# A change to a kernel

A Trainium2 kernel in raw Bass. Each change is traced through the code before it is run; then its result is given, and at the end why.

## The inputs

From the reference program:

~~~python
D_MODEL = 1024
BATCH = 1
SEQ = 512
DEPTH = 1
MIX_WIDTH = D_MODEL
DA_HEADS = 4
DA_QK_DIM = 64
DA_V_DIM = 2 * DA_QK_DIM
DA_WIDTH = DA_HEADS * DA_V_DIM
RET_HEADS = 4
RET_QK_DIM = 64
RET_V_DIM = 2 * RET_QK_DIM
RET_WIDTH = RET_HEADS * RET_V_DIM
Q_BLOCK = 128
RET_CHUNK = 128
EPS = 1e-6
DA_Q_COLS = DA_HEADS * 2 * DA_QK_DIM
DA_K_COLS = DA_HEADS * 2 * DA_QK_DIM
DA_V_COLS = DA_WIDTH
DA_G_COLS = DA_WIDTH
RET_Q_COLS = RET_HEADS * RET_QK_DIM
RET_K_COLS = RET_HEADS * RET_QK_DIM
RET_V_COLS = RET_WIDTH
RET_G_COLS = RET_WIDTH
IN_WIDTH = DA_Q_COLS + DA_K_COLS + DA_V_COLS + DA_G_COLS + RET_Q_COLS + RET_K_COLS + RET_V_COLS + RET_G_COLS
CONV_WIDTH = D_MODEL
CONV_K = 3
N_Q_HEADS = 16
N_KV_HEADS = 4
HEAD_DIM = 64
ATTN_WIDTH = N_Q_HEADS * HEAD_DIM
KV_WIDTH = N_KV_HEADS * HEAD_DIM
WINDOW = 128
BLOCK = 128
N_BRANCHES = 2
NEG_INF = -1e30
IN_COLS = sum(IN_SIZES)
SPLIT_POINTS = tuple(int(c) for c in np.cumsum(IN_SIZES)[:-1])
_drawn_inputs = setup_inputs
def setup_inputs(seed=0):
    out = dict(first_inputs(seed))
    for name, value in second_inputs(seed + 1).items():
        if name != "x":
            out[name + "_2"] = value
    return out
def setup_inputs(seed=0):
    import zlib
    import numpy as np
    out = dict(_drawn_inputs(seed))
    spreads = {}
    factors = {'norm_w': 3.102,
     'q_norm_w': 8.0,
     'k_norm_w': 8.0,
     'lambda_q1': 64.0,
     'lambda_q2': 3.71,
     'lambda_k2': 5.695,
     'subln_w': 8.0,
     'q_norm_g_2': 39.417,
     'k_norm_g_2': 33.595,
     'sinks_2': 64.0,
     'gate_b_2': 64.0,
     'norm_g_2': 3.589}
    for name, (base, spread) in spreads.items():
        noise = np.random.default_rng([zlib.crc32(name.encode()), seed]).standard_normal(out[name].shape)
        drawn = base * np.exp(spread * noise) if base else spread * noise
        out[name] = __import__('jax').numpy.asarray(drawn.astype(out[name].dtype))
    for name, factor in factors.items():
        out[name] = (out[name] * factor).astype(out[name].dtype)
    return out
~~~

## The kernel

This version passes the check below. Parts that the changes do not touch are left out, as marked.

~~~python
from contextlib import ExitStack
import concourse.bass as bass
from concourse import mybir
F32 = mybir.dt.float32
F32R = mybir.dt.float32r
I32 = mybir.dt.int32
ALU = mybir.AluOpType
ACT = mybir.ActivationFunctionType
AXX = mybir.AxisListType.X
P = 128
S = 512
ST = S // P
D = 1024
KC = D // P
EPS = 1e-6
LAMBDA_INIT = 0.8 - 0.6
HD = 64
QK_SCALE = HD ** -0.5
DA_HEADS = 4
RET_HEADS = 4
KV_HEADS = 4
GROUP = 4
TAB = (2 * ST - 1) * P
CENTRE = (ST - 1) * P
BIG = 1e30
R_GATE = 3 * KC
R_KW = R_GATE + 2 * KC
ROWS = R_KW + 5
SLOTS = 4
RSQRT_SEED = 0x5F3759DF
NAT, TRA = "natural", "transposed"
(U_K, U_Q, U_V, U_RQK, U_RV, U_GA, U_GR, U_O0, U_O1, U_KV, U_Q20, U_Q21, U_Z0, U_Z1) = range(14)
U_CONV = 14
U_GATE_A = U_CONV + KC
U_GATE_B = U_GATE_A + KC // 2
U_OUT = U_GATE_B + KC // 2
UNITS = U_OUT + 2
PIECES = 4 * UNITS
CV, CB, CC, CZ, Q2, K2, Z2, G2 = 0, 1024, 2048, 3072, 4096, 5120, 5632, 6656
def unit_columns(u):
    if u < U_CONV:
        return [
            (NAT, [("w_in", 512)]), (NAT, [("w_in", 0)]), (NAT, [("w_in", 1024)]),
            (TRA, [("w_in", 2048 + P * j) for j in range(4)]), (NAT, [("w_in", 2560)]),
            (TRA, [("w_in", 1536 + P * j) for j in range(4)]), (TRA, [("w_in", 3072 + P * j) for j in range(4)]),
            (NAT, [("w_out", 0)]), (NAT, [("w_out", 512)]),
            (NAT, [("w_in_2", K2)]), (NAT, [("w_in_2", Q2)]), (NAT, [("w_in_2", Q2 + 512)]),
            (TRA, [("w_in_2", Z2 + P * j) for j in range(4)]),
            (TRA, [("w_in_2", Z2 + 512 + P * j) for j in range(4)])][u]
    if u < U_GATE_A:
        t = u - U_CONV
        return TRA, [("w_in_2", c + P * t) for c in (CV, CC, CB, CZ)]
    if u < U_OUT:
        t = 2 * ((u - U_GATE_A) % (KC // 2))
        gate, other = (G2, "w_conv_out_2") if u < U_GATE_B else (G2 + D, "w_attn_out_2")
        return TRA, [("w_in_2", gate + P * t), (other, P * t), ("w_in_2", gate + P * t + P), (other, P * t + P)]
    return NAT, [("w_out_2", 512 * (u - U_OUT))]
UNIT = [unit_columns(u) for u in range(UNITS)]
NATURAL_BEFORE = [sum(UNIT[v][0] == NAT for v in range(u)) for u in range(UNITS)]
def tile_number(u, j):
    return 8 + 4 * u + j + (8 if u >= U_KV else 0)
DA_STEPS = DA_HEADS * ST
WIN_STEPS = ST * KV_HEADS
DA_FIRST = 4 * U_RQK
WIN_FIRST = 4 * U_Z0 + 5
def steps_after(n, half):
    out = []
    if (n, half) == (4 * U_Q + 2, 1):
        out += [("KT", j) for j in range(4)]
    if (n, half) == (4 * U_V + 2, 1):
        out += [("QT", j) for j in range(4)]
    if (n, half) == (4 * U_Q20 + 2, 1):
        out += [("KT2", j) for j in range(4)]
    if (n, half) == (4 * U_Q21 + 2, 1):
        out += [("QT2", j) for j in range(4)]
    if (n, half) == (4 * U_Z0 + 2, 1):
        out += [("QT2", 4 + j) for j in range(4)]
    g = 2 * (n - DA_FIRST) + half
    if 3 <= g < DA_STEPS + 3:
        out.append(("AV", g - 3))
    if 2 <= g < DA_STEPS + 2:
        out.append(("TW", g - 2))
    if 0 <= g < DA_STEPS:
        out.append(("S", g))
    r = g - DA_STEPS - 1
    if 2 <= r < DA_STEPS + 2:
        out.append(("RA", r - 2))
    if 0 <= r < DA_STEPS:
        out.append(("RS", r))
    finals = {19: 0, 21: 1, 23: 2, 25: 3, 27: 4, 29: 5, 33: 6, 36: 7}
    if g in finals:
        out.append(("F", finals[g]))
    a = 2 * (n - WIN_FIRST) + half
    if 4 <= a < WIN_STEPS + 4:
        out.append(("F2", a - 4))
    if 0 <= a < WIN_STEPS:
        out.append(("S2", a))
    if 1 <= a < WIN_STEPS + 1:
        out.append(("TPa", a - 1))
    if 2 <= a < WIN_STEPS + 2:
        out.append(("AV2", a - 2))
    if 1 <= a < WIN_STEPS + 1:
        out.append(("TPb", a - 1))
    s = a - (WIN_STEPS + 5)
    if 0 <= s < 2 * KC and s % 2 == 0:
        out.append(("OS", s // 2))
    return out
STEPS = {(n, half): steps_after(n, half) for n in range(PIECES) for half in range(2)}
BANK_T_USERS = ("KT", "QT", "TW", "F", "KT2", "QT2", "TPa", "TPb", "F2")
T_USE = {}
for _n in range(PIECES):
    for _half in range(2):
        for _step in STEPS[(_n, _half)]:
            if _step[0] in BANK_T_USERS:
                T_USE[_step] = len(T_USE)
def tiles_done(n, half):
    u, q = divmod(n, 4)
    if UNIT[u][0] == TRA:
        return [(u, q)] if half == 1 else []
    return [(u, 2 * half), (u, 2 * half + 1)] if q == 3 else []
def build(nc, a):
    with ExitStack() as ctx:
        def sb(name, shape, dt=F32, stack=ctx):
            return stack.enter_context(nc.sbuf_tensor(name, shape, dt))
        def sem(name):
            return ctx.enter_context(nc.semaphore(name))
        w_raw = sb("w_raw", [P, SLOTS, D])
        w_hi = sb("w_hi", [P, SLOTS, D], F32R)
        w_lo = sb("w_lo", [P, SLOTS, D], F32R)
        xt_hi = sb("xt_hi", [P, KC, S], F32R)
        xt_lo = sb("xt_lo", [P, KC, S], F32R)
        ident = sb("ident", [P, P])
        mask = sb("mask", [P, 2 * P])
        rows = sb("rows", [ROWS, P]); cols = sb("cols", [P, ROWS])
        qws = sb("qws", [P, 1]); q2ws = sb("q2ws", [P, 1]); sub_s = sb("sub_s", [P, 1])
        lam_v = sb("lam_v", [P, 4, HD]); lam_s = sb("lam_s", [P, 2]); lam_e = sb("lam_e", [P, 2]); lam = sb("lam", [P, 1])
        lam_j = sb("lam_j", [P, HD])
        dec = sb("dec", [P, 8]); dec_a = sb("dec_a", [P, 8]); dec_e = sb("dec_e", [P, 8])
        dec_z = sb("dec_z", [P, 8]); dec_q = sb("dec_q", [P, 8]); dec_p = sb("dec_p", [P, 8])
        log_g = sb("log_g", [P, 8]); neg_log_b = sb("neg_log_b", [P, 4])
        sink = sb("sink", [P, 16]); neg_sink = sb("neg_sink", [P, 16])
        half_b = sb("half_b", [P, 16])
        ssq = sb("ssq", [P, 4]); ssq_half = sb("ssq_half", [P, 4, 2])
        rs_v = sb("rs_v", [P, 32]); rs_y = sb("rs_y", [P, 32]); rs_t = sb("rs_t", [P, 32])
        mx = sb("mx", [P, 2, 2]); neg_mx = sb("neg_mx", [P, 2, 2]); den = sb("den", [P, 2, 2])
        rec = sb("rec", [P, 2, 2]); lam_rec = sb("lam_rec", [P, 2, 1])
        mx2 = sb("mx2", [P, 4, 4]); neg_m2 = sb("neg_m2", [P, 4, 4]); sink_m = sb("sink_m", [P, 4, 4])
        den2 = sb("den2", [P, 4, 4]); sink_e = sb("sink_e", [P, 4, 4]); rec2 = sb("rec2", [P, 4, 4])
        conv_w = cols[:, 0:R_GATE].rearrange("p (k t) -> p k t", k=3)
# ... lines 150 to 190 left out
        pT = sb("pT", [P, 2, 2, 512], stack=two)
        o2n = sb("o2n", [P, 4, 256], stack=two)
        sq2 = sb("sq2", [P, S], stack=two)
        vt = sb("vt", [P, S], stack=two)
# ... lines 195 to 198 left out
        norm_2 = gT2[:, 0:2, :].rearrange("p c s -> p (c s)")
        stage2 = prob2[:].rearrange("p a b s -> p (a b s)").rearrange("p (t s) -> p t s", t=4)
        proj = ctx.enter_context(nc.psum_tensor("proj", [P, SLOTS, S], F32))
        score = ctx.enter_context(nc.psum_tensor("score", [P, 2, S], F32))
        bank_t = ctx.enter_context(nc.psum_tensor("bank_t", [P, S], F32))
        bank_o = ctx.enter_context(nc.psum_tensor("bank_o", [P, S], F32))
        x_landed = [sem(f"x_landed{s}") for s in range(ST)]
        x_again = sem("x_again")
        params = sem("params")
        rows_turned = sem("rows_turned")
        norm_1_landed = sem("norm_1_landed")
        norm_2_landed = sem("norm_2_landed")
        raw_landed = [sem(f"raw_landed{i}") for i in range(SLOTS)]
        slot_open = sem("slot_open")
        hi_done = sem("hi_done")
        w_split = sem("w_split")
        piece_done = sem("piece_done")
        natural_done = sem("natural_done")
        evacuated = [sem(f"evacuated{b}") for b in range(SLOTS)]
        xt_done = sem("xt_done")
        xt_hi_done = sem("xt_hi_done")
        setup = sem("setup")
        setup_mask = sem("setup_mask")
        diff_done = sem("diff_done")
        ssq_done = sem("ssq_done")
        xs_done = sem("xs_done")
        dec_abs = sem("dec_abs"); dec_exp = sem("dec_exp")
        lam_sum = sem("lam_sum"); lam_exp = sem("lam_exp")
        weights_ready = sem("weights_ready")
        sq_done = sem("sq_done"); sq_used = sem("sq_used")
        heads_done = sem("heads_done")
        t_done = sem("t_done"); t_free = sem("t_free")
        scores_done = sem("scores_done"); score_read = sem("score_read")
        neg_max = sem("neg_max"); exp_done = sem("exp_done"); weight_done = sem("weight_done")
        av_done = sem("av_done"); o_free = sem("o_free"); o_normed = sem("o_normed")
        decay_arg = sem("decay_arg"); decay_done = sem("decay_done")
        ret_scores = sem("ret_scores"); ret_weight = sem("ret_weight")
        th_done = sem("th_done"); mixed = sem("mixed")
        scores2 = sem("scores2"); score2_read = sem("score2_read"); neg_max2 = sem("neg_max2")
        exp2_done = sem("exp2_done"); av2_done = sem("av2_done"); o2_normed = sem("o2_normed")
        o2_split = sem("o2_split"); yc_done = sem("yc_done"); merged = sem("merged")
        cv_zero = sem("cv_zero")
        act_chain = sem("act_chain"); dve_chain = sem("dve_chain"); pool_chain = sem("pool_chain")
        out_written = sem("out_written")
        def wait_tile(eng, u, j):
            if UNIT[u][0] == NAT and j < 3:
                eng.wait_ge(natural_done, 3 * NATURAL_BEFORE[u] + j + 1)
            else:
                eng.wait_ge(piece_done, 4 * u + j + 1)
        def wait_evacuated(eng, u, j):
            eng.wait_ge(evacuated[j], tile_number(u, j) // 4 + 1)
        def bank(u, j):
            return proj[:, j, :]
        N_PARAMS = 18
        block = ctx.enter_context(nc.Block())
        @block.sync
        def _(sp):
            for s in range(ST):
                sp.dma_start(x_in[:, s, :], a["x"][0, s * P:(s + 1) * P, :]).then_inc(x_landed[s], 16)
            for n in range(PIECES):
                u, q = divmod(n, 4)
                kind, cols = UNIT[u]
                if n >= SLOTS:
                    sp.wait_ge(w_split, n - SLOTS + 1)
                if kind == NAT:
                    w, c = cols[0]
                    src = a[w][0, 256 * q:256 * q + 256, c:c + 512].rearrange("(k p) c -> p k c", p=P)
                    dst = w_raw[:, n % SLOTS, :].rearrange("p (k c) -> p k c", k=2)
                else:
                    w, c = cols[q]
                    src = a[w][0, :, c:c + P].rearrange("(k p) c -> p k c", p=P)
                    dst = w_raw[:, n % SLOTS, :].rearrange("p (k c) -> p k c", k=KC)
                sp.dma_start(dst, src).then_inc(raw_landed[n % SLOTS], 16)
            for h in range(2):
                for s in range(ST):
                    wait_evacuated(sp, U_OUT + h, s)
                    sp.dma_start(a["out"][0, s * P:(s + 1) * P, h * 512:(h + 1) * 512],
                                 x1[:, s, h * 512:(h + 1) * 512]).then_inc(out_written, 16)
            sp.wait_ge(out_written, 16 * 2 * ST)
        @block.gpsimd
        def _(pool):
            pool.memset(ident[:], 0.0).then_inc(pool_chain, 1)
            pool.wait_ge(pool_chain, 1)
            pool.affine_select(out=ident[:], in_=ident[:], compare_op=ALU.not_equal, fill=1.0, base=0,
                               pattern=[[-1, P]], channel_multiplier=1).then_inc(setup, 1)
            pool.iota(table[:, 0, :].bitcast(I32), pattern=[[1, TAB]], base=-CENTRE, channel_multiplier=-1).then_inc(setup, 1)
# ... lines 285 to 291 left out
            def split(n, slot):
                pool.tensor_scalar(w_hi[:, slot, :], w_raw[:, slot, :], 1.0, 1.0, ALU.mult, ALU.mult).then_inc(hi_done, 1)
                pool.wait_ge(hi_done, n + 1)
                pool.tensor_tensor(w_lo[:, slot, :], w_raw[:, slot, :], w_hi[:, slot, :].bitcast(F32),
                                   ALU.subtract).then_inc(w_split, 1)
# ... lines 297 to 306 left out
        def _(act):
# ... lines 308 to 320 left out
            def done(ins):
                chain[0] += 1
                ins.then_inc(act_chain, 1)
                act.wait_ge(act_chain, chain[0])
# ... lines 325 to 327 left out
            def take_xt(b):
                for i in range(8):
                    half, s = divmod(i, ST)
                    act.wait_ge(xt_done, 8 * b + i + 1)
                    act.activation(xt_hi[:, 4 * half:4 * half + 4, s * P:(s + 1) * P],
                                   proj[:, s, :].rearrange("p (k r) -> p k r", k=4), ACT.Copy).then_inc(xt_hi_done, 1)
# ... lines 334 to 339 left out
            def square(dst, src):
                if squares[0]:
                    act.wait_ge(sq_used, squares[0])
                act.activation(dst, src, ACT.Square).then_inc(sq_done, 1)
                squares[0] += 1
            last_tanh = ()
            for n in range(PIECES):
                for half in range(2):
                    for u, j in tiles_done(n, half):
# ... lines 349 to 353 left out
                        b = bank(u, j)
                        if u in (U_K, U_Q):
                            if u == U_Q:
                                act.wait_ge(t_done, T_USE[("KT", 3)] + 1)
                            act.activation(stage[:, j, :], b, ACT.Copy).then_inc(evacuated[j], 1)
                            wait_evacuated(act, u, j)
                            square(sq[:], stage[:, j, :])
                        elif u in (U_V, U_RV):
                            act.activation((va if u == U_V else vr)[:, j, :], b, ACT.Copy).then_inc(evacuated[j], 1)
                        elif u == U_RQK:
                            act.activation(rqkT[:, j, :], b, ACT.Copy, scale=1.0 if j < 2 else QK_SCALE).then_inc(evacuated[j], 1)
# ... lines 365 to 371 left out
                        elif u == U_KV:
# ... lines 373 to 375 left out
                            square(sq2[:, 0:256], stage2[:, j, 0:256])
                        elif u in (U_Q20, U_Q21):
                            if u == U_Q20:
                                act.wait_ge(heads_done, 8 + ST)
                            else:
                                act.wait_ge(t_done, T_USE[("QT2", 3)] + 1)
                            act.activation(stage2[:, j, :], b, ACT.Copy).then_inc(evacuated[j], 1)
                            wait_evacuated(act, u, j)
# ... lines 384 to 401 left out
                    for kind, m in STEPS[(n, half)]:
                        if kind in ("KT", "QT"):
                            if (kind, m) == ("KT", 0):
                                act.wait_ge(weights_ready, 1)
                            act.wait_ge(t_done, T_USE[(kind, m)] + 1)
                            act.activation((kT if kind == "KT" else qT)[:, m, :], bank_t[:], ACT.Copy,
                                           scale=(kw if kind == "KT" else qws[:])).then_inc(t_free, 1)
                        elif kind == "TW":
                            act.wait_ge(t_done, T_USE[(kind, m)] + 1)
                            if m >= 2:
                                act.wait_ge(av_done, m - 1)
                            act.activation(wT[:, m % 2, :], bank_t[:], ACT.Copy).then_inc(t_free, 1)
                        elif kind == "S":
                            act.wait_ge(neg_max, m + 1)
# ... lines 416 to 419 left out
                        elif kind in ("AV", "RA") and m % ST == ST - 1:
                            h = m // ST + (DA_HEADS if kind == "RA" else 0)
                            act.wait_ge(av_done, ST * h + ST)
                            if h >= 4:
                                act.wait_ge(t_done, T_USE[("F", h - 4)] + 1)
                            o = o_raw[:, h % 4, :, :].rearrange("p i v -> p (i v)")
                            act.activation(o, bank_o[:], ACT.Copy).then_inc(o_free, 1)
                            act.wait_ge(o_free, h + 1)
                            square(sq[:], o)
                        elif kind in ("KT2", "QT2"):
                            act.wait_ge(t_done, T_USE[(kind, m)] + 1)
                            act.activation((kT2 if kind == "KT2" else qT2)[:, m, :], bank_t[:], ACT.Copy,
                                           scale=(k2w if kind == "KT2" else q2ws[:])).then_inc(t_free, 1)
                        elif kind == "S2":
                            width = P if m < KV_HEADS else 2 * P
# ... lines 435 to 438 left out
                            act.activation(sink_e[:, m % 4, :], sink_m[:, m % 4, :], ACT.Exp).then_inc(exp2_done, 1)
                        elif kind == "TPa":
                            act.wait_ge(t_done, T_USE[(kind, m)] + 1)
                            if m >= 2:
                                act.wait_ge(av2_done, m - 1)
                            chunks = 1 if m < KV_HEADS else 2
                            act.activation(pT[:, m % 2, 0, :].rearrange("p (r x) -> p r x", r=2)[:, :, 0:chunks * P],
                                           bank_t[:].rearrange("p (r x) -> p r x", r=2)[:, :, 0:chunks * P],
                                           ACT.Copy).then_inc(t_free, 1)
                    g = 2 * (n - DA_FIRST) + half
                    if DA_STEPS - 1 <= g < DA_STEPS - 1 + 4 * RET_HEADS and (g - DA_STEPS + 1) % 4 == 0:
# ... lines 450 to 460 left out
        def _(dve):
            chain = [0]
            def done(ins):
                chain[0] += 1
                ins.then_inc(dve_chain, 1)
                dve.wait_ge(dve_chain, chain[0])
            def rsqrt(n, width):
                v, y, t = rs_v[:, 0:n], rs_y[:, 0:n], rs_t[:, 0:n]
                done(dve.tensor_scalar(v, v, 1.0 / width, EPS, ALU.mult, ALU.add))
                done(dve.tensor_scalar(t.bitcast(I32), v.bitcast(I32), 1, None, ALU.logical_shift_right))
                done(dve.tensor_scalar(y.bitcast(I32), t.bitcast(I32), -1.0, float(RSQRT_SEED), ALU.mult, ALU.add))
                for _ in range(3):
                    done(dve.scalar_tensor_tensor(out=t, in0=y, scalar=-0.5, in1=y, op0=ALU.mult, op1=ALU.mult))
                    done(dve.tensor_tensor(t, t, v, ALU.mult))
                    done(dve.scalar_tensor_tensor(out=y, in0=t, scalar=1.5, in1=y, op0=ALU.add, op1=ALU.mult))
            def take_xt_low(b):
                for i in range(8):
                    half, s = divmod(i, ST)
                    dve.wait_ge(xt_hi_done, 8 * b + i + 1)
                    dst = (slice(None), slice(4 * half, 4 * half + 4), slice(s * P, (s + 1) * P))
                    dve.tensor_tensor(xt_lo[dst], proj[:, s, :].rearrange("p (k r) -> p k r", k=4),
                                      xt_hi[dst].bitcast(F32), ALU.subtract).then_inc(evacuated[s], 1)
# ... lines 483 to 493 left out
            dve.wait_ge(rows_turned, 1)
            done(dve.tensor_copy(cols[:], bank_t[:, 0:ROWS]))
            done(dve.tensor_tensor_reduce(lam_j[:], lam_v[:, 0, :], lam_v[:, 2, :], 1.0, 0.0, ALU.mult, ALU.add, lam_s[:, 0:1]))
            dve.tensor_tensor_reduce(lam_j[:], lam_v[:, 1, :], lam_v[:, 3, :], 1.0, 0.0, ALU.mult, ALU.add,
# ... lines 498 to 512 left out
            done(dve.tensor_scalar(dec_p[:], dec_p[:], 2.0, None, ALU.mult))
            done(dve.scalar_tensor_tensor(out=log_g[:], in0=dec[:], scalar=0.0, in1=dec_p[:], op0=ALU.min, op1=ALU.subtract))
            done(dve.tensor_scalar(neg_log_b[:], log_g[:, 4:8], -1.0, None, ALU.mult))
            dve.wait_ge(lam_exp, 1)
# ... lines 517 to 520 left out
            def distance_table(h):
                slope = 2.0 ** (-8.0 * (h + 1) / DA_HEADS)
                done(dve.tensor_scalar(table[:, h % 2, :], diff[:], -slope, None, ALU.mult))
                done(dve.scalar_tensor_tensor(out=table[:, h % 2, :], in0=diff[:], scalar=slope, in1=table[:, h % 2, :],
                                              op0=ALU.mult, op1=ALU.max))
            def decay_exponent(h):
                done(dve.tensor_scalar(table[:, h % 2, :], diff[:], neg_log_b[:, h:h + 1], None, ALU.mult))
                dve.scalar_tensor_tensor(out=table[:, h % 2, :], in0=diff[:], scalar=log_g[:, h:h + 1], in1=table[:, h % 2, :],
                                         op0=ALU.mult, op1=ALU.min).then_inc(decay_arg, 1)
            distance_table(0)
            distance_table(1)
            sums = [0]
            def head_sums(dst, buf, heads):
                sums[0] += 1
                dve.wait_ge(sq_done, sums[0])
                dve.tensor_reduce(dst, buf.rearrange("p (h d) -> p h d", h=heads), AXX, ALU.add).then_inc(sq_used, 1)
            tanhs = [0]
            for n in range(PIECES):
                for half in range(2):
                    for u, j in tiles_done(n, half):
                        b = bank(u, j)
                        if u in (U_K, U_Q, U_KV, U_Q20, U_Q21):
                            heads = 4 if u == U_KV else 8
                            st, buf = (stage, sq) if u < U_KV else (stage2, sq2)
                            head_sums(rs_v[:, heads * j:heads * j + heads], buf[:, 0:heads * HD], heads)
                            if j == 3:
                                dve.wait_ge(sq_used, sums[0])
                                rsqrt(4 * heads, HD)
                                for s in range(ST):
# ... lines 550 to 556 left out
                                    else:
                                        dve.tensor_tensor(src, src, y.unsqueeze(2).broadcast_to([P, heads, HD]),
                                                          ALU.mult).then_inc(heads_done, 1)
                        elif u in (U_GA, U_GR, U_Z0, U_Z1):
                            tanhs[0] += 1
                            dve.wait_ge(th_done, tanhs[0])
                            dst = gT[:, 4 * (u - U_GA) + j, :] if u <= U_GR else gT2[:, 4 * (u - U_Z0) + j, :]
                            dve.scalar_tensor_tensor(out=dst, in0=(th if u <= U_GR else th2)[:], scalar=1.0, in1=b,
                                                     op0=ALU.add, op1=ALU.mult).then_inc(evacuated[j], 1)
# ... lines 566 to 623 left out
                    for kind, m in STEPS[(n, half)]:
                        if kind == "S":
# ... lines 626 to 628 left out
                            if m >= 2:
                                dve.wait_ge(t_done, T_USE[("TW", m - 2)] + 1)
                            for mp in range(2):
                                dve.tensor_tensor_reduce(prob[:, sl, mp, :], score[:, mp, :], table[:, h % 2, CENTRE - i * P:CENTRE - i * P + S],
# ... lines 633 to 645 left out
                        elif kind == "RS":
# ... lines 647 to 650 left out
                            if m < 2:
                                dve.wait_ge(t_done, T_USE[("TW", DA_STEPS - 2 + m)] + 1)
                            else:
                                dve.wait_ge(av_done, DA_STEPS + m - 1)
# ... lines 655 to 664 left out
                            o = o_raw[:, h % 4, :, :]
                            dve.tensor_tensor(o, o, rs_y[:, 0:ST].unsqueeze(2).broadcast_to([P, ST, P]), ALU.mult).then_inc(o_normed, 1)
                        elif kind == "F":
                            dve.wait_ge(t_done, T_USE[(kind, m)] + 1)
                            wait_evacuated(dve, U_GA + m // 4, m % 4)
                            dve.scalar_tensor_tensor(out=gT[:, m, :], in0=bank_t[:], scalar=sub_s[:, 0:1] if m < DA_HEADS else 0.5,
                                                     in1=gT[:, m, :], op0=ALU.mult, op1=ALU.mult).then_inc(t_free, 1)
                            dve.wait_ge(t_free, T_USE[(kind, m)] + 1)
                            done(dve.tensor_copy(mix_hi[:, m, :], gT[:, m, :]))
                            dve.tensor_tensor(mix_lo[:, m, :], gT[:, m, :], mix_hi[:, m, :].bitcast(F32), ALU.subtract).then_inc(mixed, 1)
                        elif kind == "S2":
                            i, j = divmod(m, KV_HEADS)
                            width = P if i == 0 else 2 * P
                            if m == 0:
                                dve.wait_ge(setup_mask, 1)
                            dve.wait_ge(scores2, m + 1)
                            if m >= 2:
                                dve.wait_ge(t_done, T_USE[("TPb", m - 2)] + 1)
                            for r in range(GROUP):
                                last = dve.tensor_tensor_reduce(
                                    prob2[:, m % 2, r, 0:width], score[:, r % 2, (r // 2) * 256:(r // 2) * 256 + width],
                                    mask[:, 2 * P - width:2 * P], 1.0, -3e38, ALU.subtract, ALU.max, mx2[:, m % 4, r:r + 1])
                            last.then_inc(score2_read, 1)
                            dve.wait_ge(score2_read, m + 1)
                            done(dve.scalar_tensor_tensor(out=neg_m2[:, m % 4, :], in0=mx2[:, m % 4, :], scalar=-1.0,
                                                          in1=neg_sink[:, 4 * j:4 * j + 4], op0=ALU.mult, op1=ALU.min))
                            dve.tensor_tensor(sink_m[:, m % 4, :], neg_m2[:, m % 4, :], sink[:, 4 * j:4 * j + 4], ALU.add).then_inc(neg_max2, 1)
                        elif kind == "TPb":
                            dve.wait_ge(t_done, T_USE[(kind, m)] + 1)
                            if m >= 2:
                                dve.wait_ge(av2_done, m - 1)
                            chunks = 1 if m < KV_HEADS else 2
                            dve.tensor_copy(pT[:, m % 2, 1, :].rearrange("p (r x) -> p r x", r=2)[:, :, 0:chunks * P],
                                            bank_t[:].rearrange("p (r x) -> p r x", r=2)[:, :, 0:chunks * P]).then_inc(t_free, 1)
                        elif kind == "AV2":
                            dve.wait_ge(exp2_done, m + 1)
                            done(dve.tensor_tensor(den2[:, m % 4, :], den2[:, m % 4, :], sink_e[:, m % 4, :], ALU.add))
                            done(dve.reciprocal(rec2[:, m % 4, :], den2[:, m % 4, :]))
                            dve.wait_ge(av2_done, m + 1)
                            if m >= 4:
                                dve.wait_ge(t_done, T_USE[("F2", m - 4)] + 1)
                            dve.tensor_tensor(o2n[:, m % 4, :].rearrange("p (r d) -> p r d", r=GROUP),
                                              bank_o[:, 0:256].rearrange("p (r d) -> p r d", r=GROUP),
                                              rec2[:, m % 4, :].unsqueeze(2).broadcast_to([P, GROUP, HD]), ALU.mult).then_inc(o2_normed, 1)
                        elif kind == "F2":
                            i, j = divmod(m, KV_HEADS)
                            dve.wait_ge(t_done, T_USE[(kind, m)] + 1)
                            for c in (2 * j, 2 * j + 1):
                                wait_evacuated(dve, U_Z0 + c // 4, c % 4)
                            g2 = gT2[:, 2 * j:2 * j + 2, i * P:(i + 1) * P]
                            dve.scalar_tensor_tensor(out=g2, in0=bank_t[:, 0:256].rearrange("p (c r) -> p c r", c=2), scalar=0.5,
                                                     in1=g2, op0=ALU.mult, op1=ALU.mult).then_inc(t_free, 1)
                        elif kind == "OS":
                            dve.wait_ge(t_free, T_USE[("F2", WIN_STEPS - 1)] + 1)
                            done(dve.tensor_copy(o2_hi[:, m, :], gT2[:, m, :]))
                            dve.tensor_tensor(o2_lo[:, m, :], gT2[:, m, :], o2_hi[:, m, :].bitcast(F32), ALU.subtract).then_inc(o2_split, 1)
        @block.tensor
        def _(pe):
            def products(out, left, right, first, last):
                pe.matmul(out, left[0], right[0], start=first, stop=False)
                pe.matmul(out, left[0], right[1], start=False, stop=False)
                return pe.matmul(out, left[1], right[0], start=False, stop=last)
            def transposes(step, sources, outs):
                if T_USE[step]:
                    pe.wait_ge(t_free, T_USE[step])
                for src, dst in zip(sources, outs):
                    last = pe.transpose(dst, src, ident[:])
                last.then_inc(t_done, 1)
            def row_transposes(b, xs):
                for i in range(8):
                    half, s = divmod(i, ST)
                    pe.wait_ge(xs_done, ST * b + s + 1)
                    use = half + (0 if b == 0 else tile_number(U_O1, s) // 4 + 1)
                    if use:
                        pe.wait_ge(evacuated[s], use)
                    for k in range(4):
                        c = 4 * half + k
                        last = pe.transpose(proj[:, s, k * P:(k + 1) * P], xs[:, s, c * P:(c + 1) * P], ident[:])
                    last.then_inc(xt_done, 1)
            def quarters(t):
                return [t[:, c * P:(c + 1) * P] for c in range(4)]
            def step(kind, m):
                if kind in ("KT", "QT"):
                    pe.wait_ge(heads_done, ST if kind == "KT" else 2 * ST)
                    transposes((kind, m), [stage[:, s, m * P:(m + 1) * P] for s in range(ST)], quarters(bank_t))
                elif kind == "S":
                    h, i = divmod(m, ST)
                    if m == 0:
                        pe.wait_ge(t_free, T_USE[("QT", 3)] + 1)
                    else:
                        pe.wait_ge(score_read, 2 * m)
                    for mp in range(2):
                        r = slice(mp * HD, (mp + 1) * HD)
                        last = pe.matmul(score[:, mp, :], qT[r, h, i * P:(i + 1) * P], kT[r, h, :], start=True, stop=True)
                    last.then_inc(scores_done, 1)
                elif kind == "TW":
                    pe.wait_ge(weight_done, m + 1)
                    transposes((kind, m), quarters(prob[:, m % 2, 0, :]), quarters(bank_t))
                elif kind == "AV":
                    h, i = divmod(m, ST)
                    pe.wait_ge(t_free, T_USE[("TW", m)] + 1)
                    if m == 0:
                        for j in range(ST):
                            wait_evacuated(pe, U_V, j)
                    if i == 0 and h:
                        pe.wait_ge(o_free, h)
                    for c in range(4):
                        last = pe.matmul(bank_o[:, i * P:(i + 1) * P], wT[:, m % 2, c * P:(c + 1) * P],
                                         va[:, c, h * P:(h + 1) * P], start=(c == 0), stop=(c == 3))
                    last.then_inc(av_done, 1)
                elif kind == "RS":
                    h, i = divmod(m, ST)
# ... lines 777 to 784 left out
                    for c in range(4):
                        k = ST - 1 - c
                        last = pe.matmul(score[:, m % 2, c * P:(c + 1) * P], rqkT[r, 2 + h // 2, k * P:(k + 1) * P],
                                         rqkT[r, h // 2, i * P:(i + 1) * P], start=True, stop=True)
                    last.then_inc(ret_scores, 1)
                elif kind == "RA":
                    h, i = divmod(m, ST)
# ... lines 792 to 797 left out
                    for c in range(4):
                        last = pe.matmul(bank_o[:, i * P:(i + 1) * P], prob[:, m % 2, 0, c * P:(c + 1) * P],
                                         vr[:, ST - 1 - c, h * P:(h + 1) * P], start=(c == 0), stop=(c == 3))
                    last.then_inc(av_done, 1)
                elif kind == "F":
                    pe.wait_ge(o_normed, m + 1)
                    transposes((kind, m), [o_raw[:, m % 4, i, :] for i in range(ST)], quarters(bank_t))
                elif kind == "KT2":
                    pe.wait_ge(heads_done, 3 * ST)
                    transposes((kind, m), [k_dup[:, s, m * P:(m + 1) * P] for s in range(ST)], quarters(bank_t))
                elif kind == "QT2":
                    pe.wait_ge(heads_done, (4 + m // 4) * ST)
                    transposes((kind, m), [stage2[:, s, (m % 4) * P:(m % 4 + 1) * P] for s in range(ST)], quarters(bank_t))
                elif kind == "S2":
                    i, j = divmod(m, KV_HEADS)
                    keys = slice(max(i - 1, 0) * P, (i + 1) * P)
                    width = P if i == 0 else 2 * P
                    if m == 0:
                        pe.wait_ge(t_free, T_USE[("QT2", 7)] + 1)
                        pe.wait_ge(ret_weight, DA_STEPS)
                    else:
                        pe.wait_ge(score2_read, m)
                    for r in range(GROUP):
                        half = slice((r % 2) * HD, (r % 2 + 1) * HD)
                        last = pe.matmul(score[:, r % 2, (r // 2) * 256:(r // 2) * 256 + width],
                                         qT2[half, 2 * j + r // 2, i * P:(i + 1) * P], kT2[half, j, keys], start=True, stop=True)
                    last.then_inc(scores2, 1)
                elif kind in ("TPa", "TPb"):
                    pe.wait_ge(exp2_done, m + 1)
                    chunks = 1 if m < KV_HEADS else 2
                    first = 0 if kind == "TPa" else 2
                    pairs = [(r, c) for r in range(2) for c in range(chunks)]
                    transposes((kind, m), [prob2[:, m % 2, first + r, c * P:(c + 1) * P] for r, c in pairs],
                               [bank_t[:, (2 * r + c) * P:(2 * r + c + 1) * P] for r, c in pairs])
                elif kind == "AV2":
                    i, j = divmod(m, KV_HEADS)
                    pe.wait_ge(t_free, T_USE[("TPb", m)] + 1)
                    if m == 0:
                        for s in range(ST):
                            wait_evacuated(pe, U_KV, s)
                        pe.wait_ge(o_free, DA_HEADS + RET_HEADS)
                    else:
                        pe.wait_ge(o2_normed, m)
                    chunks = 1 if i == 0 else 2
                    for r in range(GROUP):
                        for c in range(chunks):
                            tile = i - chunks + 1 + c
                            last = pe.matmul(bank_o[:, r * HD:(r + 1) * HD], pT[:, m % 2, r // 2, (2 * (r % 2) + c) * P:(2 * (r % 2) + c + 1) * P],
                                             v2[:, tile, j * HD:(j + 1) * HD], start=(c == 0), stop=(c == chunks - 1))
                    last.then_inc(av2_done, 1)
                elif kind == "F2":
                    pe.wait_ge(o2_normed, m + 1)
                    transposes((kind, m), [o2n[:, m % 4, c * P:(c + 1) * P] for c in range(2)], quarters(bank_t)[0:2])
            pe.wait_ge(setup, 1)
            row_transposes(0, xs_1)
            pe.wait_ge(params, 16 * N_PARAMS)
            pe.transpose(bank_t[:, 0:ROWS], rows[:], ident[0:ROWS, 0:ROWS]).then_inc(rows_turned, 1)
            for n in range(PIECES):
                u, q = divmod(n, 4)
                slot = n % SLOTS
                if u == U_KV and q == 0:
                    row_transposes(1, xs_2)
                if u in (U_O0, U_O1):
                    left = (mix_hi, mix_lo)
                elif u >= U_OUT:
                    left = (yc_hi, yc_lo)
                else:
                    left = (xt_hi, xt_lo)
                if UNIT[u][0] == NAT:
                    w = [t[:, slot, :].rearrange("p (k c) -> p k c", k=2) for t in (w_hi, w_lo)]
                    order = [(kk, s) for kk in range(2) for s in range(ST)] if q < 3 else [(kk, s) for s in range(ST) for kk in range(2)]
                    for e, (kk, s) in enumerate(order):
                        if q == 0 and kk == 0:
                            pe.wait_ge(evacuated[s], tile_number(u, s) // 4)
                        if u == U_O0 and (s == 0 or q == 3):
                            pe.wait_ge(mixed, 2 * q + kk + 1)
                        if u == U_OUT and (s == 0 or q == 3):
                            pe.wait_ge(merged, 2 * q + kk + 1)
                        if e == 0:
                            pe.wait_ge(w_split, n + 1)
                        k = 2 * q + kk
                        last = products(bank(u, s), [t[:, k, s * P:(s + 1) * P] for t in left], [t[:, kk, :] for t in w],
                                        k == 0, k == KC - 1)
                        if e == 7:
                            last.then_inc(piece_done, 1)
                        elif q == 3 and kk == 1:
                            last.then_inc(natural_done, 1)
                        if e % 4 == 3:
                            for kind, m in STEPS[(n, e // 4)]:
                                step(kind, m)
                else:
                    w = [t[:, slot, :].rearrange("p (k c) -> p k c", k=KC) for t in (w_hi, w_lo)]
                    right = left
# ... lines 891 to 898 left out
                    for k in range(KC):
                        last = products(bank(u, q), [t[:, k, :] for t in w], [t[:, k, :] for t in right], k == 0, k == KC - 1)
                        if k == KC - 1:
                            last.then_inc(piece_done, 1)
                        if k % 4 == 3:
                            for kind, m in STEPS[(n, k // 4)]:
                                step(kind, m)
_INS = ["x", "norm_w", "w_in", "q_norm_w", "k_norm_w", "lambda_q1", "lambda_k1", "lambda_q2", "lambda_k2", "subln_w",
        "ret_decay_fwd", "ret_decay_bwd", "w_out", "norm_g_2", "w_in_2", "conv_w_2", "q_norm_g_2", "k_norm_g_2",
        "sinks_2", "w_conv_out_2", "w_attn_out_2", "gate_b_2", "w_out_2"]
def kernel(**inputs):
# ... lines 910 to 915 left out
    for name in _INS:
        v = _np.ascontiguousarray(inputs[name])
        arrays[f"in_{name}_dram"] = v
        args[name] = nc.dram_tensor(f"in_{name}_dram", v.shape, _mybir.dt.from_np(v.dtype), kind="ExternalInput").ap()
    args["out"] = nc.dram_tensor("out_0_dram", (1, S, D), _mybir.dt.float32, kind="ExternalOutput").ap()
# ... lines 921 to 924 left out
~~~

## The check

Each version is built for the chip and then run in the instruction-level simulator with its race detector on. The run must end, and the outputs must be finite and agree with the reference within bounds. A version can fail by a data race, a semaphore race, a deadlock, NaN or inf, wrong values, a read of memory that it has not written, or a refusal by the build. The simulator fills memory that was never written with NaN and refuses most reads of bytes that still belong to an earlier tile.

## Change 1, to the kernel above

~~~diff
--- before.py
+++ after.py
@@ -63,18 +63,13 @@
 WIN_STEPS = ST * KV_HEADS
 DA_FIRST = 4 * U_RQK
 WIN_FIRST = 4 * U_Z0 + 5
+TURNS = [("KT", U_Q, 0), ("QT", U_V, 0), ("KT2", U_Q20, 0), ("QT2", U_Q21, 0), ("QT2", U_Z0, 4)]
 def steps_after(n, half):
     out = []
-    if (n, half) == (4 * U_Q + 2, 1):
-        out += [("KT", j) for j in range(4)]
-    if (n, half) == (4 * U_V + 2, 1):
-        out += [("QT", j) for j in range(4)]
-    if (n, half) == (4 * U_Q20 + 2, 1):
-        out += [("KT2", j) for j in range(4)]
-    if (n, half) == (4 * U_Q21 + 2, 1):
-        out += [("QT2", j) for j in range(4)]
-    if (n, half) == (4 * U_Z0 + 2, 1):
-        out += [("QT2", 4 + j) for j in range(4)]
+    for kind, unit, first in TURNS:
+        j = 2 * (n - 4 * unit) + half - 3
+        if 0 <= j < 4:
+            out.append((kind, first + j))
     g = 2 * (n - DA_FIRST) + half
     if 3 <= g < DA_STEPS + 3:
         out.append(("AV", g - 3))
@@ -93,10 +88,10 @@
     a = 2 * (n - WIN_FIRST) + half
     if 4 <= a < WIN_STEPS + 4:
         out.append(("F2", a - 4))
+    if 1 <= a < WIN_STEPS + 1:
+        out.append(("TPa", a - 1))
     if 0 <= a < WIN_STEPS:
         out.append(("S2", a))
-    if 1 <= a < WIN_STEPS + 1:
-        out.append(("TPa", a - 1))
     if 2 <= a < WIN_STEPS + 2:
         out.append(("AV2", a - 2))
     if 1 <= a < WIN_STEPS + 1:
@@ -106,7 +101,7 @@
         out.append(("OS", s // 2))
     return out
 STEPS = {(n, half): steps_after(n, half) for n in range(PIECES) for half in range(2)}
-BANK_T_USERS = ("KT", "QT", "TW", "F", "KT2", "QT2", "TPa", "TPb", "F2")
+BANK_T_USERS = ("KT", "QT", "TW", "F", "KT2", "QT2", "TPa", "TPb")
 T_USE = {}
 for _n in range(PIECES):
     for _half in range(2):
@@ -236,6 +231,7 @@
         th_done = sem("th_done"); mixed = sem("mixed")
         scores2 = sem("scores2"); score2_read = sem("score2_read"); neg_max2 = sem("neg_max2")
         exp2_done = sem("exp2_done"); av2_done = sem("av2_done"); o2_normed = sem("o2_normed")
+        o2_turned = sem("o2_turned"); o2_gated = sem("o2_gated")
         o2_split = sem("o2_split"); yc_done = sem("yc_done"); merged = sem("merged")
         cv_zero = sem("cv_zero")
         act_chain = sem("act_chain"); dve_chain = sem("dve_chain"); pool_chain = sem("pool_chain")
@@ -702,20 +698,20 @@
                             done(dve.reciprocal(rec2[:, m % 4, :], den2[:, m % 4, :]))
                             dve.wait_ge(av2_done, m + 1)
                             if m >= 4:
-                                dve.wait_ge(t_done, T_USE[("F2", m - 4)] + 1)
+                                dve.wait_ge(o2_turned, m - 3)
                             dve.tensor_tensor(o2n[:, m % 4, :].rearrange("p (r d) -> p r d", r=GROUP),
                                               bank_o[:, 0:256].rearrange("p (r d) -> p r d", r=GROUP),
                                               rec2[:, m % 4, :].unsqueeze(2).broadcast_to([P, GROUP, HD]), ALU.mult).then_inc(o2_normed, 1)
                         elif kind == "F2":
                             i, j = divmod(m, KV_HEADS)
-                            dve.wait_ge(t_done, T_USE[(kind, m)] + 1)
+                            dve.wait_ge(o2_turned, m + 1)
                             for c in (2 * j, 2 * j + 1):
                                 wait_evacuated(dve, U_Z0 + c // 4, c % 4)
                             g2 = gT2[:, 2 * j:2 * j + 2, i * P:(i + 1) * P]
-                            dve.scalar_tensor_tensor(out=g2, in0=bank_t[:, 0:256].rearrange("p (c r) -> p c r", c=2), scalar=0.5,
-                                                     in1=g2, op0=ALU.mult, op1=ALU.mult).then_inc(t_free, 1)
+                            dve.scalar_tensor_tensor(out=g2, in0=bank_o[:, 256:512].rearrange("p (c r) -> p c r", c=2), scalar=0.5,
+                                                     in1=g2, op0=ALU.mult, op1=ALU.mult).then_inc(o2_gated, 1)
                         elif kind == "OS":
-                            dve.wait_ge(t_free, T_USE[("F2", WIN_STEPS - 1)] + 1)
+                            dve.wait_ge(o2_gated, WIN_STEPS)
                             done(dve.tensor_copy(o2_hi[:, m, :], gT2[:, m, :]))
                             dve.tensor_tensor(o2_lo[:, m, :], gT2[:, m, :], o2_hi[:, m, :].bitcast(F32), ALU.subtract).then_inc(o2_split, 1)
         @block.tensor
@@ -838,6 +834,8 @@
                         pe.wait_ge(o_free, DA_HEADS + RET_HEADS)
                     else:
                         pe.wait_ge(o2_normed, m)
+                    if m >= 2:
+                        pe.wait_ge(o2_gated, m - 1)
                     chunks = 1 if i == 0 else 2
                     for r in range(GROUP):
                         for c in range(chunks):
@@ -846,8 +844,12 @@
                                              v2[:, tile, j * HD:(j + 1) * HD], start=(c == 0), stop=(c == chunks - 1))
                     last.then_inc(av2_done, 1)
                 elif kind == "F2":
-                    pe.wait_ge(o2_normed, m + 1)
-                    transposes((kind, m), [o2n[:, m % 4, c * P:(c + 1) * P] for c in range(2)], quarters(bank_t)[0:2])
+                    pe.wait_ge(o2_normed, min(m + 2, WIN_STEPS))
+                    if m:
+                        pe.wait_ge(o2_gated, m)
+                    for c in range(2):
+                        last = pe.transpose(bank_o[:, (2 + c) * P:(3 + c) * P], o2n[:, m % 4, c * P:(c + 1) * P], ident[:])
+                    last.then_inc(o2_turned, 1)
             pe.wait_ge(setup, 1)
             row_transposes(0, xs_1)
             pe.wait_ge(params, 16 * N_PARAMS)
~~~

### Trace

1. Diff in order.
 - `TURNS` replaces five blocks of four transposes in one half-piece with one transpose per half-piece (`bank_t`, `t_done`, `t_free`).
 - TPa moves ahead of S2 in each window step (program order on PE and ACT).
 - "F2" leaves `BANK_T_USERS`, so `T_USE` has no F2 entries.
 - New semaphores `o2_turned` and `o2_gated`.
 - DVE's AV2, F2 and OS use them; F2 reads `bank_o[:, 256:512]`.
 - PE's AV2 gains a wait on `o2_gated`; F2 writes `bank_o` columns 256 to 511.

2. `j = 2 * (n - 4 * unit) + half - 3`. For KT with `U_Q` = 1: piece 5 half 1 gives j=0, (6,0) gives 1, (6,1) gives 2, (7,0) gives 3. QT falls on (9,1) to (11,0), KT2 on (41,1) to (43,0), QT2 0..3 on (45,1) to (47,0), QT2 4..7 on (49,1) to (51,0). All 20 transposes remain, once each, in the same relative order. The DA steps start at n=12, the last `finals` entry g=36 is n=30, and the window starts at n=53, so no `bank_t` user interleaves with them.

3. Does the last transpose, now in the piece whose tiles overwrite `stage`, deadlock? ACT at (7,0) does `tiles_done` first: `act.wait_ge(t_done, T_USE[("KT", 3)] + 1)`, value 4, before its own KT 3 copy. PE's KT 3 needs `t_free` >= 3, which ACT's copies at (5,1), (6,0) and (6,1) supply. PE reaches it after four product groups of piece 7, which need no ACT work from (7,0). So `t_done` reaches 4, ACT writes `stage`, then copies `bank_t`. The same wait guards QT2 3 at (47,0) for U_Q21: QT2 2 is freed at (46,1). No cycle, and `stage` is not overwritten under the transposes.

4. U_Q20 at (43,0) waits only `heads_done` >= 12 while KT2 3 may still be reading. KT2's source is `k_dup`, and the tile writes `stage2`, which covers `prob2` entirely (2·4·256 = 4 × 512). The allocation of `k_dup` lies in left-out lines; the U_Q20 tile carried no wait for KT2 on PE, only the DVE count, which fits a separate buffer. Likewise `va` at (11,0) is written possibly before QT 3 reads `stage`. The placement of `stage` and `va` is left out (partly left out: kernel, step 4); no printed line makes them share bytes.

5. Are the earlier starts backed by data? KT waits `heads_done` 4, QT 8, KT2 12, QT2 16 and 20. These come from DVE at n = 3, 7, 39, 43, 47, all before the waiting half-piece and none dependent on it. KT 0 has `T_USE` 0 and no `t_free` wait, but `heads_done` follows DVE's `cols` copy out of `bank_t` in its program, which `done` waits out. S m=0 and S2 m=0 still wait for QT 3 and QT2 7 to be freed.
 The earlier writes of `kT2` at (41,1) follow U_O1's last matmuls (n=35) and the second row transposes on PE.

6. TPa before S2. At window step a, PE runs F2(a-4), TPa(a-1), S2(a), AV2(a-2), TPb(a-1). TPa(a-1) waits `exp2_done` >= a, from ACT's S2(a-1), fed by PE's S2(a-1) one step earlier. It does not need S2(a). TPa also waits `t_free` for TPb(a-2), which DVE copied in step a-1. DVE at a: F2, S2(a), AV2(a-2), TPb(a-1); S2(a) needs PE's S2(a), which needs only `score2_read` >= a. ACT takes TPa's copy and then S2(a), whose input comes later. The `pT` reuse wait, `av2_done` >= m-1 = a-2, is AV2(a-3) from step a-1. The cycle question closes with every producer earlier.

7. `T_USE` in the window now runs TPa0, TPb0, TPa1, TPb1. TPb(m) waits TPa's copy by ACT; TPa(m+1) waits TPb's copy by DVE. Increments of `t_free` by two engines are therefore serialised by PE's waits, and AV2's wait at `T_USE[("TPb", m)] + 1` names exactly one state. All printed uses of `T_USE[("F2", ...)]` are replaced. PE's F2 calls `pe.transpose` directly, so it looks up no missing key.

8. `bank_o` is now shared by AV2 (columns 0-255), F2 (256-511) and DVE reads of both; the Trainium skill's PSUM page says two engines on one bank and quadrant collide even at disjoint columns. Can PE's F2 write meet DVE's AV2 read? F2(m) waits `o2_normed` >= m+2. At a=4, F2(0) waits 2: AV2 0 and 1 are read out, AV2(2) is not yet issued. At a=10, F2(6) waits 8, covering AV2 0..7; the next AV2 is 8. At a=18, F2(14) waits 16; at 19, F2(15) waits min(17,16)=16. Every AV2 issued before is read. This closes that pair.

9. Can PE's AV2 write meet DVE's F2 read? AV2(m) waits `o2_gated` >= m-1. At a=4, AV2(2) waits 1, so F2(0) is gated. At a=10, AV2(8) waits 7, F2 0..6, the newest. At a=17, AV2(15) waits 14, F2 0..13. AV2 0 and 1 precede any F2. F2 against the preceding F2's read: `o2_gated` >= m. No collision remains. PE's TPb goes to `bank_t`, and S2 to `score`.

10. Do the new waits deadlock? At a, PE's F2(a-4) needs AV2(a-3) normalised and F2(a-5) gated, both in DVE's step a-1. DVE's F2(a-4) then needs, of the new semaphores, only `o2_turned` a-3, and stands first in DVE's step a. PE's AV2(a-2) needs that gate. DVE's S2(a) lies after its F2, and PE issues S2(a) before AV2. No circular wait. The tail at a=18 and 19 has no AV2.

11. `o2n` reuse: AV2(m) on DVE waits `o2_turned` >= m-3, meaning F2(0..m-4) completed; at m=4 it waits 1, at m=15 it waits 12. The buffer m % 4 is free.

12. Accumulation bits: AV2's `start=(c == 0)` clears the whole bank's bits, not data. Each r group finishes before the next start; the transposes are finished and read before AV2 begins and never fall inside a group. Transposes are fp32 into 4-byte columns, all written before the read; DVE takes a single PSUM tensor. Operand shapes match: [128, 2, 128] for `in0` and `g2`.

13. OS waits `o2_gated` >= 16, all F2 gates done, equivalent to the old wait on the last F2. Each new semaphore has one incrementing engine in queue order.

14. Nothing on the printed lines fails. The riskiest new access is F2's PE write into `bank_o` beside DVE's reads; `pe.wait_ge(o2_normed, min(m + 2, WIN_STEPS))` and `pe.wait_ge(o2_gated, m - 1)` close it. The remaining doubt is the left-out aliasing and unprinted uses of F2's old counts. Forecast: it passes.

Verdict before the run: it passes the check (chance of passing: 88 in 100).

### Result

The version passed the check.

## Why change 1 passed

A near version failed with a data race:

~~~text
PsumBankConflict: PSUM bank conflict (core 0): DVE READ(bank_o) and the earlier PE WRITE(bank_o) both use PSUM bank 7, partitions 0-31, and nothing orders them: the earlier instruction is PE instruction #2297 and engine DVE is only synchronized with PE instructions through #2283.
Prior Instruction I-5601 :  PE Matmult out=[dt.float32@bank_o_set+384:[[512, 128], [1, 128]]] in=[dt.float32@ident_set:[[128, 128], [1, 128]], dt.float32@o2n_set+896:[[1024, 128], [1, 128]]] start_tensor_calc=True stop_tensor_calc=True is_transpose=True tile_size=(128, 128) tile_position=(0, 0)  update:S[o2_turned]++1
[cut]
~~~

From that version to this one:

~~~diff
--- before.py
+++ after.py
@@ -846,4 +846,6 @@
                 elif kind == "F2":
                     pe.wait_ge(o2_normed, min(m + 2, WIN_STEPS))
+                    if m:
+                        pe.wait_ge(o2_gated, m)
                     for c in range(2):
                         last = pe.transpose(bank_o[:, (2 + c) * P:(3 + c) * P], o2n[:, m % 4, c * P:(c + 1) * P], ident[:])
~~~

The likeliest break is the last F2, at m = 15. F2 now writes `bank_o` columns 256 to 511 from PE while DVE reads the same columns. The Trainium skill's PSUM page says two engines on one bank and quadrant at once collide.

For m = 1 to 14, F2(m) is already covered: the preceding AV2(m+1) did `pe.wait_ge(o2_gated, m - 1)`, which for its own index is `o2_gated` >= m. AV2 stops at 15, whose wait is 14. F2(14) and F2(15) both wait `o2_normed` >= 16, so that wait separates nothing between them. Only `pe.wait_ge(o2_gated, m)` with value 15 makes F2(15) wait for DVE's read of F2(14).

The near version lacks exactly that line. Its message names a transpose into `bank_o_set+384` from `o2n_set+896`: slot 3, c = 1, which fits m = 15. DVE is synchronized through PE #2283. Twelve product matmuls and two transposes bring PE to #2297, so #2283 fits F2(14)'s last transpose. The DVE read is likely F2(14)'s; its instruction is not in the part of the message shown. There F2(15) would also overwrite the columns F2(14) still has to read.

The trace in hindsight. The forecast was right. Step 9 decided it: "F2 against the preceding F2's read: `o2_gated` >= m", though it did not run m = 15, the only trip where that wait adds an ordering.

Step 14 is false where it says `min(m + 2, WIN_STEPS)` and `pe.wait_ge(o2_gated, m - 1)` "close it". The near version has both lines and still conflicts; F2's own `pe.wait_ge(o2_gated, m)` closes it.

Step 4 rested on left-out allocations of `k_dup`, `va` and `stage`. The pass settles those for the simulator's run only; a run on the chip is not run.

To carry over. When two engines come to share a PSUM bank through a software pipeline, check the last trips, where one stage has ended and its waits no longer cover the other stage.
